# A change to a kernel

A Trainium2 kernel in raw Bass. Each change is traced through the code before it is run; then its result is given, and at the end why.

## The inputs

From the reference program:

~~~python
D_MODEL = 1024
BATCH = 1
SEQ = 256
DEPTH = 1
HEAD_DIM = 64
N_HEADS = D_MODEL // HEAD_DIM
N_HEADS_MOBA = N_HEADS // 2
N_HEADS_DIL = N_HEADS - N_HEADS_MOBA
MOBA_BLOCK = 256
MOBA_TOPK = 3
Q_BLOCK = 128
DILATED_BRANCHES = ((128, 1), (512, 4), (2048, 16))
D_FF = ((8 * D_MODEL // 3 + 255) // 256) * 256
ROPE_THETA = 10000.0
RMS_EPS = 1e-6
NEG_INF = -1e30
ATTN_SCALE = 1.0 / math.sqrt(HEAD_DIM)
kernel_name = "hybrid_moba_dilated_parallel_heads"
_drawn_inputs = setup_inputs
def setup_inputs(seed: int = 0) -> dict:
    key = jax.random.key(seed)
    ks = jax.random.split(key, 12)
    f32 = jnp.float32
    x = jax.random.normal(ks[0], (BATCH, SEQ, D_MODEL), f32)
    attn_norm = 1.0 + 0.02 * jax.random.normal(ks[1], (D_MODEL,), f32)
    w_in = jax.random.normal(ks[2], (D_MODEL, 3 * D_MODEL), f32) * D_MODEL ** -0.5
    moba_out_norm = 1.0 + 0.02 * jax.random.normal(ks[3], (N_HEADS_MOBA * HEAD_DIM,), f32)
    dil_out_norm = 1.0 + 0.02 * jax.random.normal(ks[4], (N_HEADS_DIL * HEAD_DIM,), f32)
    w_out = jax.random.normal(ks[5], (D_MODEL, D_MODEL), f32) * D_MODEL ** -0.5
    ffn_norm = 1.0 + 0.02 * jax.random.normal(ks[6], (D_MODEL,), f32)
    w_gate = jax.random.normal(ks[7], (D_MODEL, D_FF), f32) * D_MODEL ** -0.5
    w_up = jax.random.normal(ks[8], (D_MODEL, D_FF), f32) * D_MODEL ** -0.5
    w_down = jax.random.normal(ks[9], (D_FF, D_MODEL), f32) * D_FF ** -0.5
    final_norm = 1.0 + 0.02 * jax.random.normal(ks[10], (D_MODEL,), f32)
    return {"x": x, "attn_norm": attn_norm, "w_in": w_in,
            "moba_out_norm": moba_out_norm, "dil_out_norm": dil_out_norm,
            "w_out": w_out, "ffn_norm": ffn_norm, "w_gate": w_gate,
            "w_up": w_up, "w_down": w_down, "final_norm": final_norm}
def setup_inputs(seed=0):
    import zlib
    import numpy as np
    out = dict(_drawn_inputs(seed))
    spreads = {}
    factors = {'moba_out_norm': 5.565, 'dil_out_norm': 5.325, 'ffn_norm': 4.907, 'final_norm': 2.935}
    for name, (base, spread) in spreads.items():
        noise = np.random.default_rng([zlib.crc32(name.encode()), seed]).standard_normal(out[name].shape)
        drawn = base * np.exp(spread * noise) if base else spread * noise
        out[name] = __import__('jax').numpy.asarray(drawn.astype(out[name].dtype))
    for name, factor in factors.items():
        out[name] = (out[name] * factor).astype(out[name].dtype)
    return out
~~~

## The kernel

This version passes the check below.

~~~python
import concourse.bass as bass
from concourse import mybir
from contextlib import ExitStack
SEQ, D_MODEL, HEAD_DIM, D_FF = 256, 1024, 64, 2816
EPS = 1e-6
P = 128
SH = SEQ // P
KT = D_MODEL // P
NB = 512
GW = D_MODEL // 2
GH = GW // HEAD_DIM
HPAIRS = GH // 2
RING = 12
QUAD = 4
NQ = RING // QUAD
FC = 256
NCH = D_FF // FC
FT = FC // P
QKV_BLOCKS = 6 * KT
OUT_BLOCKS = KT * D_MODEL // NB
GU_BLOCKS = KT
DOWN_BLOCKS = FT * D_MODEL // NB
STEP_BLOCKS = GU_BLOCKS + DOWN_BLOCKS
FFN0 = QKV_BLOCKS + OUT_BLOCKS
STEP1 = FFN0 + GU_BLOCKS
LAG_HI, LAG_LO = 2, 4
BLOCKS = FFN0 + NCH * STEP_BLOCKS
PAIRS = BLOCKS // 2
HI0, LO0 = (STEP1 + RING - LAG_HI) // 2, (STEP1 + RING - LAG_LO) // 2
SC_TILES = 6
C_ID, C_COS, C_SIN, C_MASK = 0, P, P + SH * HEAD_DIM, P + 2 * SH * HEAD_DIM
MASK_W = P + SEQ
C_END = C_MASK + 2 * MASK_W
G_ATTN, G_MIX, G_FFN, G_END = 0, KT, 2 * KT, 3 * KT
PLAN = {
    7: [("take", 0)],
    12: [("turn", 0, 0, 0)],
    14: [("turn", 0, 0, 1)],
    15: [("take", 1)],
    20: [("turn", 0, 1, 0)],
    21: [("turn", 0, 1, 1)],
    22: [("score", 0, 0)],
    23: [("take", 2)],
    24: [("score", 0, 1)],
    25: [("probs", 0, 0)],
    26: [("probs", 0, 1), ("values", 0, 0)],
    27: [("values", 0, 1), ("score", 0, 2)],
    28: [("probs", 0, 2)],
    29: [("probs", 0, 3), ("values", 0, 2)],
    30: [("values", 0, 3)],
    31: [("probs", 0, 4), ("take", 3)],
    32: [("probs", 0, 5), ("values", 0, 4)],
    33: [("values", 0, 5)],
    34: [("oturn", 0, 0)],
    36: [("turn", 1, 0, 0)],
    37: [("turn", 1, 0, 1)],
    39: [("take", 4), ("oturn", 0, 1)],
    42: [("turn", 1, 1, 0)],
    44: [("turn", 1, 1, 1)],
    45: [("score", 1, 0)],
    47: [("score", 1, 1), ("take", 5)],
    48: [("probs", 1, 0)],
    49: [("probs", 1, 1), ("values", 1, 0)],
    50: [("values", 1, 1), ("score", 1, 2), ("probs", 1, 2)],
    51: [("probs", 1, 3), ("values", 1, 2), ("residual", 0)],
    52: [("values", 1, 3), ("oturn", 1, 0)],
    53: [("probs", 1, 4)],
    54: [("probs", 1, 5), ("values", 1, 4)],
    55: [("values", 1, 5), ("residual", 1), ("oturn", 1, 1)],
    59: [("residual", 2)],
    61: [("ffnturn", 0)],
    62: [("ffnturn", 1)],
    63: [("residual", 3)],
}
STEPS = [(i, item) for i in range(FFN0) for item in PLAN.get(i, [])]
TURNS = [item for _, item in STEPS if item[0] in ("turn", "probs", "oturn")]
BANK6 = {item: n for n, item in enumerate(TURNS)}
def attention_tile(u_tile):
    u, r = u_tile // 2, u_tile % 2
    if u == 0:
        return 0, [2 * i + r for i in range(4)], P
    return 1, [4 * (u - 1) + 2 * i + r for i in range(2)], SEQ
def build(nc, x, x_turned, weights, gains, final_norm, table, out):
    f32, f32r, bf16 = mybir.dt.float32, mybir.dt.float32r, mybir.dt.bfloat16
    ALU, ACT = mybir.AluOpType, mybir.ActivationFunctionType
    ctx = ExitStack()
    with ctx:
        def sb(name, shape, dt=f32):
            return ctx.enter_context(nc.sbuf_tensor(name, shape, dt))
        def sem(name):
            return ctx.enter_context(nc.semaphore(name))
        raw = sb("raw", [P, RING, NB])
        w_hi = sb("w_hi", [P, RING, NB], f32r)
        w_lo = sb("w_lo", [P, RING, NB], f32r)
        xs = sb("xs", [P, SH, D_MODEL])
        tab = sb("tab", [P, C_END])
        gain = sb("gain", [P, G_END])
        xT = sb("xT", [P, KT, SEQ])
        gain_out = sb("gain_out", [P, D_MODEL])
        scaled = sb("scaled", [P, 2, NB])
        x_hi = sb("x_hi", [P, KT, SEQ], f32r)
        x_lo = sb("x_lo", [P, KT, SEQ], f32r)
        o_hi = sb("o_hi", [P, KT, SEQ], f32r)
        o_lo = sb("o_lo", [P, KT, SEQ], f32r)
        qk = sb("qk", [P, 2, SH, GW])
        rot = sb("rot", [P, 2, SH, GW])
        rope_a = sb("rope_a", [P, GW])
        rope_b = sb("rope_b", [P, GW])
        vals = sb("vals", [P, 2, SH, GW])
        qkT = sb("qkT", [P, 2, 2, HPAIRS, SEQ])
        probs = sb("probs", [P, 4, NB])
        probsT = sb("probsT", [P, 2, NB])
        o_sb = sb("o_sb", [P, 2, SH, GW])
        neg_max = sb("neg_max", [P, 2, SH, GH])
        sums = sb("sums", [P, 2, SH, GH])
        rsums = sb("rsums", [P, 2, SH, GH])
        junk = sb("junk", [P, D_MODEL], bf16)
        silu = sb("silu", [P, SH, FC])
        hid = sb("hid", [P, SH, FC])
        h_hi = sb("h_hi", [P, FT * SH, P], f32r)
        h_lo = sb("h_lo", [P, FT * SH, P], f32r)
        ssq = sb("ssq", [P, 10])
        ssq2 = sb("ssq2", [P, 10])
        msq = sb("msq", [P, 10])
        rstd = sb("rstd", [P, 10])
        neg_half = sb("neg_half", [P, 10])
        bank = [ctx.enter_context(nc.psum_tensor(f"bank{i}", [P, NB], f32)) for i in range(8)]
        hidden = (h_hi[:].rearrange("p a s -> p (a s)"), h_lo[:].rearrange("p a s -> p (a s)"))
        hidden_last = (o_hi[:, 0:FT, :].rearrange("p a s -> p (a s)"), o_lo[:, 0:FT, :].rearrange("p a s -> p (a s)"))
        ident = tab[:, C_ID:C_ID + P]
        raw_full = [sem(f"raw_full{i}") for i in range(NQ)]
        in_x = [sem(f"in_x{s}") for s in range(SH)]
        in_xT = [sem(f"in_xT{j}") for j in range(KT // 2)]
        raw_first = sem("raw_first")
        in_gain = sem("in_gain")
        in_ident = sem("in_ident")
        in_tab = sem("in_tab")
        in_gout = sem("in_gout")
        hi_ready = sem("hi_ready")
        lo_ready = sem("lo_ready")
        blk_done = sem("blk_done")
        xt_pe = sem("xt_pe")
        xt_gained = sem("xt_gained")
        xt_hi = sem("xt_hi")
        xt_lo = sem("xt_lo")
        taken = sem("taken")
        rope_mul = sem("rope_mul")
        rotated = sem("rotated")
        b6_full = sem("b6_full")
        b6_free = sem("b6_free")
        scored = sem("scored")
        max_ready = sem("max_ready")
        exp_done = sem("exp_done")
        valued = sem("valued")
        rsum_ready = sem("rsum_ready")
        o_ready = sem("o_ready")
        ot_hi = sem("ot_hi")
        ot_lo = sem("ot_lo")
        sq_done = sem("sq_done")
        consts_ready = sem("consts_ready")
        msq_step = sem("msq_step")
        rstd_ready = sem("rstd_ready")
        res_done = sem("res_done")
        silu_done = sem("silu_done")
        hid_ready = sem("hid_ready")
        ht_pe = sem("ht_pe")
        ht_hi = sem("ht_hi")
        ht_lo = sem("ht_lo")
        fin_ready = sem("fin_ready")
        out_sent = sem("out_sent")
        RSTD_ORDER = ["attn", "o00", "o01", "o10", "o11", "ffn", "final"]
        rstd_count = {n: i + 1 for i, n in enumerate(RSTD_ORDER)}
        block = ctx.enter_context(nc.Block())
        @block.sync
        def _(sp):
            def load_xT(j):
                sp.dma_start(xT[:, 2 * j:2 * j + 2, :], x_turned[:, 2 * j:2 * j + 2, :]).then_inc(in_xT[j], 16)
            def quad(q, pos):
                sp.dma_start(raw[:, pos * QUAD:(pos + 1) * QUAD, :].rearrange("p b n -> p (b n)"),
                             weights[bass.ds(q, 1), :, :].rearrange("q p n -> (q p) n")).then_inc(raw_full[pos], 16)
            load_xT(0)
            sp.dma_start(raw[:, 0:2, :].rearrange("p b n -> p (b n)"), weights[0, :, 0:2 * NB]).then_inc(raw_first, 16)
            load_xT(1)
            sp.dma_start(raw[:, 2:4, :].rearrange("p b n -> p (b n)"),
                         weights[0, :, 2 * NB:4 * NB]).then_inc(raw_full[0], 16)
            load_xT(2)
            quad(1, 1)
            load_xT(3)
            quad(2, 2)
            for s in range(SH):
                sp.dma_start(xs[:, s, :], x[0, s * P:(s + 1) * P, :]).then_inc(in_x[s], 16)
            with sp.Fori(1, BLOCKS // RING) as r:
                for pos in range(NQ):
                    sp.wait_ge(lo_ready, r * (RING // 2) + (2 * pos + 2 - RING // 2))
                    quad(r * NQ + pos, pos)
            for q in range(BLOCKS // RING * NQ, BLOCKS // QUAD):
                sp.wait_ge(lo_ready, 2 * q - 4)
                quad(q, q % NQ)
            for s in range(SH):
                for n in range(2):
                    sp.wait_ge(fin_ready, 2 * s + n + 1)
                    sp.dma_start(out[0, s * P:(s + 1) * P, n * NB:(n + 1) * NB],
                                 xs[:, s, n * NB:(n + 1) * NB]).then_inc(out_sent, 16)
            sp.wait_ge(out_sent, 16 * 2 * SH)
        @block.tensor
        def _(pe):
            def three_pass(dst, a_hi, a_lo, slot, first, last):
                w1, w2 = w_hi[:, slot, :], w_lo[:, slot, :]
                pe.matmul(dst, a_hi, w1, start=first, stop=False)
                pe.matmul(dst, a_hi, w2, start=False, stop=False)
                return pe.matmul(dst, a_lo, w1, start=False, stop=last)
            def x_turn(j):
                dst = bank[4 + j]
                for a in range(2):
                    for s in range(SH):
                        kt = 2 * j + a
                        ins = pe.transpose(dst[:, a * SEQ + s * P:a * SEQ + (s + 1) * P],
                                           xs[:, s, kt * P:(kt + 1) * P], ident)
                ins.then_inc(xt_pe, 1)
            def item(it):
                kind = it[0]
                if kind == "turn":
                    _, g, qk_i, s = it
                    if it == TURNS[0]:
                        pe.wait_ge(in_ident, 16)
                    pe.wait_ge(rotated, g * 4 + qk_i * 2 + s + 1)
                    if BANK6[it]:
                        pe.wait_ge(b6_free, BANK6[it])
                    for p in range(HPAIRS):
                        ins = pe.transpose(bank[6][:, p * P:(p + 1) * P], rot[:, qk_i, s, p * P:(p + 1) * P], ident)
                    ins.then_inc(b6_full, 1)
                elif kind == "score":
                    _, g, u = it
                    pe.wait_ge(b6_free, BANK6[("turn", g, 1, 1)] + 1)
                    done = (g * 3 + u) * 2
                    if done:
                        pe.wait_ge(max_ready, done)
                    half, _, keys = attention_tile(2 * u)
                    for i in range(NB // keys):
                        for r in range(2):
                            head = attention_tile(2 * u + r)[1][i]
                            rows = slice(64 * r, 64 * r + 64)
                            ins = pe.matmul(bank[4 + r][:, i * keys:(i + 1) * keys],
                                            qkT[rows, g, 0, head // 2, half * P:(half + 1) * P],
                                            qkT[rows, g, 1, head // 2, 0:keys], start=True, stop=True)
                    ins.then_inc(scored, 1)
                elif kind == "probs":
                    _, g, t = it
                    T = g * SC_TILES + t
                    pe.wait_ge(exp_done, T + 1)
                    pe.wait_ge(b6_free, BANK6[it])
                    for i in range(NB // P):
                        ins = pe.transpose(bank[6][:, i * P:(i + 1) * P], probs[:, T % 4, i * P:(i + 1) * P], ident)
                    ins.then_inc(b6_full, 1)
                elif kind == "values":
                    _, g, t = it
                    T = g * SC_TILES + t
                    half, heads, keys = attention_tile(t)
                    pe.wait_ge(b6_free, BANK6[("probs", g, t)] + 1)
                    if t == 0:
                        pe.wait_ge(taken, 2 * (3 * g + 2) + 2)
                    if t in (0, 2) and T:
                        pe.wait_ge(o_ready, g * 2 + half)
                    kb = keys // P
                    for i, head in enumerate(heads):
                        for b in range(kb):
                            at = (i * kb + b) * P
                            ins = pe.matmul(bank[7][:, head * HEAD_DIM:(head + 1) * HEAD_DIM],
                                            probsT[:, T % 2, at:at + P],
                                            vals[:, g, b, head * HEAD_DIM:(head + 1) * HEAD_DIM],
                                            start=(b == 0), stop=(b == kb - 1))
                    ins.then_inc(valued, 1)
                elif kind == "oturn":
                    _, g, s = it
                    pe.wait_ge(o_ready, g * 2 + s + 1)
                    pe.wait_ge(b6_free, BANK6[it])
                    for k in range(KT // 2):
                        ins = pe.transpose(bank[6][:, k * P:(k + 1) * P], o_sb[:, g, s, k * P:(k + 1) * P], ident)
                    ins.then_inc(b6_full, 1)
                elif kind == "ffnturn":
                    n = it[1]
                    pe.wait_ge(res_done, 6 + 2 * (n // 2))
                    if n == 2:
                        pe.wait_ge(b6_free, len(TURNS))
                    x_turn(n)
            def qkv_block(i):
                j, k = i // KT, i % KT
                if k % 2 == 0:
                    pe.wait_ge(lo_ready, i // 2 + 1)
                if j == 0:
                    pe.wait_ge(xt_lo, k + 1)
                if j >= 2 and k == 0:
                    pe.wait_ge(taken, 2 * (j - 2) + 2)
                for s in range(SH):
                    cols = slice(s * P, (s + 1) * P)
                    ins = three_pass(bank[2 * (j % 2) + s][:], x_hi[:, k, cols], x_lo[:, k, cols], i % RING,
                                     k == 0, k == KT - 1)
                ins.then_inc(blk_done, 1)
            def out_block(i, s):
                t = i - QKV_BLOCKS
                g, n, kk = t // 8, t // 4 % 2, t % 4
                if s == 0 and kk % 2 == 0:
                    pe.wait_ge(lo_ready, i // 2 + 1)
                if n == 0 and kk == 0:
                    pe.wait_ge(ot_lo, 2 * g + s + 1)
                if kk == 0:
                    if g == 0:
                        pe.wait_ge(taken, 8 + 2 * n + s + 1)
                    else:
                        pe.wait_ge(res_done, 2 * n + s + 1)
                k, cols = g * 4 + kk, slice(s * P, (s + 1) * P)
                ins = three_pass(bank[2 * n + s][:], o_hi[:, k, cols], o_lo[:, k, cols], i % RING, kk == 0, kk == 3)
                if s == SH - 1:
                    ins.then_inc(blk_done, 1)
            for i in range(QKV_BLOCKS):
                qkv_block(i)
                for it in PLAN.get(i, []):
                    item(it)
            for i in range(QKV_BLOCKS, QKV_BLOCKS + OUT_BLOCKS // 2):
                for s in range(SH):
                    out_block(i, s)
                for it in PLAN.get(i, []):
                    item(it)
            for i in range(QKV_BLOCKS + OUT_BLOCKS // 2, FFN0, QUAD):
                for s in range(SH):
                    for b in range(QUAD):
                        out_block(i + b, s)
                        if s == SH - 1:
                            for it in PLAN.get(i + b, []):
                                item(it)
            def gate_up(pair0, k, slot, first_chunk):
                if k % 2 == 0:
                    pe.wait_ge(lo_ready, pair0 + (k // 2 + 1))
                    if first_chunk:
                        pe.wait_ge(xt_lo, KT + k // 2 + 1)
                for s in range(SH):
                    cols = slice(s * P, (s + 1) * P)
                    ins = three_pass(bank[4 + s][:], x_hi[:, k, cols], x_lo[:, k, cols], slot, k == 0, k == KT - 1)
                ins.then_inc(blk_done, 1)
            def turn_hidden(c, c_is_zero):
                pe.wait_ge(hid_ready, c * 2 + 2)
                if c_is_zero:
                    pe.wait_ge(xt_gained, 4)
                else:
                    pe.wait_ge(ht_lo, c)
                for t in range(FT):
                    for s in range(SH):
                        ins = pe.transpose(bank[6][:, (t * SH + s) * P:(t * SH + s + 1) * P],
                                           hid[:, s, t * P:(t + 1) * P], ident)
                ins.then_inc(ht_pe, 1)
            def down(c, pair0, slot0, first, last):
                for t in range(FT):
                    pe.wait_ge(lo_ready, pair0 + (t + 1))
                    if t == 0:
                        pe.wait_ge(ht_lo, c + 1)
                    for n in range(2):
                        for s in range(SH):
                            ins = three_pass(bank[2 * n + s][:], h_hi[:, t * SH + s, :], h_lo[:, t * SH + s, :],
                                             slot0 + 2 * t + n, first and t == 0, False)
                        ins.then_inc(blk_done, 1)
                    if last and t == 0:
                        turn_hidden(NCH - 1, False)
            def step(c, first=False, last=False):
                pair0 = c * (STEP_BLOCKS // 2) + (STEP1 - STEP_BLOCKS) // 2
                pe.wait_ge(hid_ready, c * 2)
                for k in range(KT):
                    gate_up(pair0, k, k, False)
                    if k == 1:
                        turn_hidden(c - 1, first)
                down(c - 1, pair0 + GU_BLOCKS // 2, GU_BLOCKS, first, last)
            pe.wait_ge(xt_gained, 2)
            for k in range(KT):
                gate_up(FFN0 // 2, k, (FFN0 + k) % RING, True)
                if k == 1:
                    item(("ffnturn", 2))
                    item(("ffnturn", 3))
            pe.wait_ge(res_done, 8)
            step(1, first=True)
            with pe.Fori(2, NCH - 1) as c:
                step(c)
            step(NCH - 1, last=True)
            pe.wait_ge(lo_ready, PAIRS)
            pe.wait_ge(ht_lo, NCH)
            for s in range(SH):
                for n in range(2):
                    for t in range(FT):
                        cols = slice((t * SH + s) * P, (t * SH + s + 1) * P)
                        ins = three_pass(bank[2 * n + s][:], hidden_last[0][:, cols], hidden_last[1][:, cols],
                                         2 * t + n, False, t == FT - 1)
                    ins.then_inc(blk_done, 1)
        @block.scalar
        def _(act):
            act.dma_start(gain[:], gains[:, :]).then_inc(in_gain, 16)
            act.dma_start(tab[:, 0:P], table[:, 0:P]).then_inc(in_ident, 16)
            act.dma_start(tab[:, P:C_END], table[:, P:C_END]).then_inc(in_tab, 16)
            def split_hi(slot, pos, quad_round, done):
                if quad_round is not None:
                    act.wait_ge(raw_full[pos], quad_round)
                if done is not None:
                    act.wait_ge(blk_done, done)
                act.activation(w_hi[:, slot:slot + 2, :], raw[:, slot:slot + 2, :], ACT.Copy).then_inc(hi_ready, 1)
            def split_pair(p):
                q = p // 2
                if p == 0:
                    act.wait_ge(raw_first, 16)
                split_hi(2 * p % RING, q % NQ, 16 * (q // NQ + 1) if p else None,
                         2 * p - 10 if p >= RING // 2 else None)
            def xt_upper(n):
                act.wait_ge(xt_gained, n + 1)
                act.activation(x_hi[:, 2 * n:2 * n + 2, :].rearrange("p k s -> p (k s)"),
                               scaled[:, n % 2, :], ACT.Copy).then_inc(xt_hi, 1)
            squared = [0]
            def sum_squares(src, width, dst):
                if squared[0]:
                    act.wait_ge(sq_done, squared[0])
                squared[0] += 1
                act.activation(junk[:, 0:width], src, ACT.Square, accum_out=dst).then_inc(sq_done, 1)
            act.wait_ge(in_gain, 16)
            for n in range(KT // 2):
                act.wait_ge(in_xT[n], 16)
                for k in (2 * n, 2 * n + 1):
                    act.activation(x_hi[:, k, :], xT[:, k, :], ACT.Copy,
                                   scale=gain[:, G_ATTN + k:G_ATTN + k + 1]).then_inc(xt_hi, 1)
                split_pair(n)
            for p in range(KT // 2, (RING - LAG_HI) // 2):
                split_pair(p)
            for s in range(SH):
                act.wait_ge(in_x[s], 16)
                sum_squares(xs[:, s, :], D_MODEL, ssq[:, s:s + 1])
            def residual_squares(n):
                for s in range(SH):
                    act.wait_ge(res_done, 4 + 2 * n + s + 1)
                    sum_squares(xs[:, s, n * NB:(n + 1) * NB], NB, (ssq2 if n else ssq)[:, 6 + s:7 + s])
            def item(it):
                kind = it[0]
                if kind == "take":
                    j = it[1]
                    g, w = j // 3, j % 3
                    act.wait_ge(blk_done, j * KT + KT)
                    act.wait_ge(rstd_ready, rstd_count["attn"])
                    for s in range(SH):
                        if w < 2:
                            if g:
                                act.wait_ge(rotated, w * 2 + s + 1)
                            dst = qk[:, w, s, :]
                        else:
                            dst = vals[:, g, s, :]
                        act.activation(dst, bank[2 * (j % 2) + s][:], ACT.Copy,
                                       scale=rstd[:, s:s + 1]).then_inc(taken, 1)
                elif kind == "turn":
                    _, g, qk_i, s = it
                    act.wait_ge(b6_full, BANK6[it] + 1)
                    act.activation(qkT[:, g, qk_i, :, s * P:(s + 1) * P],
                                   bank[6][:].rearrange("p (h s) -> p h s", h=HPAIRS), ACT.Copy,
                                   scale=1.0 if qk_i else HEAD_DIM ** -0.5).then_inc(b6_free, 1)
                elif kind == "score":
                    _, g, u = it
                    for t in (2 * u, 2 * u + 1):
                        half, heads, keys = attention_tile(t)
                        T = g * SC_TILES + t
                        act.wait_ge(max_ready, T + 1)
                        for i, head in enumerate(heads):
                            piece = probs[:, T % 4, i * keys:(i + 1) * keys]
                            ins = act.activation(piece, piece, ACT.Exp, bias=neg_max[:, g, half, head:head + 1],
                                                 scale=-1.0, accum_out=sums[:, g, half, head:head + 1])
                        ins.then_inc(exp_done, 1)
                elif kind == "oturn":
                    _, g, s = it
                    n = g * 2 + s
                    sum_squares(o_sb[:, g, s, :], GW, ssq[:, 2 + n:3 + n])
                    act.wait_ge(b6_free, BANK6[it] + 1)
                    act.activation(o_hi[:, g * 4:g * 4 + 4, s * P:(s + 1) * P],
                                   scaled[:, n % 2, :].rearrange("p (k s) -> p k s", k=4), ACT.Copy).then_inc(ot_hi, 1)
                elif kind == "residual" and it[1] == 2:
                    residual_squares(0)
                elif kind == "ffnturn":
                    xt_upper(it[1])
            for i in range(FFN0):
                if i % 2:
                    split_pair((i - 1 + RING - LAG_HI) // 2)
                for it in PLAN.get(i, []):
                    if it[0] == "oturn":
                        act.wait_ge(o_ready, it[1] * 2 + it[2] + 1)
                    item(it)
            def gated(c, done, first):
                act.wait_ge(blk_done, done)
                if first:
                    act.wait_ge(rstd_ready, rstd_count["ffn"])
                for s in range(SH):
                    if not first:
                        act.wait_ge(hid_ready, c * 2 + (s - 1))
                    act.activation(silu[:, s, :], bank[4 + s][:, 0:FC], ACT.Silu,
                                   scale=rstd[:, 6 + s:7 + s]).then_inc(silu_done, 1)
            def hidden_hi(c, dst=hidden[0]):
                act.wait_ge(ht_pe, c + 1)
                act.activation(dst, bank[6][:], ACT.Copy).then_inc(ht_hi, 1)
            split_pair(37)
            split_pair(38)
            item(("ffnturn", 2))
            item(("ffnturn", 3))
            residual_squares(1)
            split_pair(39)
            split_pair(40)
            act.dma_start(gain_out[:], final_norm.partition_broadcast(P)).then_inc(in_gout, 16)
            gated(0, STEP1, True)
            def step(c, pairs):
                def split(m):
                    if m < pairs:
                        q = (HI0 + m) // 2
                        split_hi(2 * (HI0 + m) % RING, q % NQ, c * 16 + 16 * (q // NQ),
                                 c * STEP_BLOCKS + (2 * (HI0 + m) - 10 - STEP_BLOCKS))
                split(0)
                hidden_hi(c - 1)
                for m in range(1, 4):
                    split(m)
                gated(c, c * STEP_BLOCKS + (STEP1 - STEP_BLOCKS + GU_BLOCKS), False)
                split(4)
                split(5)
            with act.Fori(1, NCH - 1) as c:
                step(c, 6)
            step(NCH - 1, PAIRS - HI0 - (NCH - 2) * STEP_BLOCKS // 2)
            hidden_hi(NCH - 1, hidden_last[0])
            for s in range(SH):
                for n in range(2):
                    act.wait_ge(res_done, 8 + 2 * s + n + 1)
                    sum_squares(xs[:, s, n * NB:(n + 1) * NB], NB, (ssq2 if n else ssq)[:, 8 + s:9 + s])
        @block.vector
        def _(dve):
            def split_lo(slot, ready):
                dve.wait_ge(hi_ready, ready)
                dve.tensor_tensor(w_lo[:, slot:slot + 2, :], raw[:, slot:slot + 2, :],
                                  w_hi[:, slot:slot + 2, :].bitcast(f32), ALU.subtract).then_inc(lo_ready, 1)
            def split_pair(p):
                split_lo(2 * p % RING, p + 1)
            def xt_scale(n):
                col = G_FFN + 2 * n
                dve.wait_ge(xt_pe, n + 1)
                if n < 2:
                    dve.wait_ge(ot_lo, n + 3)
                else:
                    dve.wait_ge(xt_lo, KT + n - 1)
                dve.tensor_tensor(scaled[:, n % 2, :].rearrange("p (k s) -> p k s", k=2),
                                  bank[4 + n][:].rearrange("p (k s) -> p k s", k=2),
                                  gain[:, col:col + 2].unsqueeze(2).to_broadcast([P, 2, SEQ]),
                                  ALU.mult).then_inc(xt_gained, 1)
            def xt_lower(n):
                dst = slice(2 * n, 2 * n + 2)
                dve.wait_ge(xt_hi, KT + n + 1)
                dve.tensor_tensor(x_lo[:, dst, :].rearrange("p k s -> p (k s)"), scaled[:, n % 2, :],
                                  x_hi[:, dst, :].bitcast(f32).rearrange("p k s -> p (k s)"),
                                  ALU.subtract).then_inc(xt_lo, 1)
            for n in range(KT // 2):
                for k in (2 * n, 2 * n + 1):
                    dve.wait_ge(xt_hi, k + 1)
                    dve.scalar_tensor_tensor(x_lo[:, k, :], xT[:, k, :], gain[:, G_ATTN + k:G_ATTN + k + 1],
                                             x_hi[:, k, :].bitcast(f32), ALU.mult, ALU.subtract).then_inc(xt_lo, 1)
                split_pair(n)
            def rotate(g, w, s):
                n = g * 4 + w * 2 + s
                src = qk[:, w, s, :].rearrange("p (h d) -> p h d", h=GH)
                swapped = qk[:, w, s, :].rearrange("p (h a d) -> p h a d", h=GH, a=2)[:, :, ::-1, :]
                cos = tab[:, C_COS + s * HEAD_DIM:C_COS + (s + 1) * HEAD_DIM]
                sin = tab[:, C_SIN + s * HEAD_DIM:C_SIN + (s + 1) * HEAD_DIM]
                dve.wait_ge(taken, 2 * (3 * g + w) + s + 1)
                if n:
                    dve.wait_ge(rotated, n)
                dve.tensor_tensor(rope_a[:].rearrange("p (h d) -> p h d", h=GH), src,
                                  cos.unsqueeze(1).to_broadcast([P, GH, HEAD_DIM]), ALU.mult).then_inc(rope_mul, 1)
                dve.tensor_tensor(rope_b[:].rearrange("p (h a d) -> p h a d", h=GH, a=2), swapped,
                                  sin.rearrange("p (a d) -> p a d", a=2).unsqueeze(1)
                                  .to_broadcast([P, GH, 2, HEAD_DIM // 2]), ALU.mult).then_inc(rope_mul, 1)
                dve.wait_ge(rope_mul, 2 * n + 2)
                if g:
                    dve.wait_ge(b6_full, BANK6[("turn", 0, w, s)] + 1)
                dve.tensor_tensor(rot[:, w, s, :], rope_a[:], rope_b[:], ALU.add).then_inc(rotated, 1)
            def item(it):
                kind = it[0]
                if kind == "take" and it[1] % 3 < 2:
                    if it[1] == 0:
                        dve.wait_ge(in_tab, 16)
                    for s in range(SH):
                        rotate(it[1] // 3, it[1] % 3, s)
                elif kind == "score":
                    _, g, u = it
                    dve.wait_ge(scored, g * 3 + u + 1)
                    for t in (2 * u, 2 * u + 1):
                        half, heads, keys = attention_tile(t)
                        T = g * SC_TILES + t
                        if T >= 4:
                            old = (("probs", 0, T - 4) if T - 4 < SC_TILES else ("probs", 1, T - 4 - SC_TILES))
                            dve.wait_ge(b6_full, BANK6[old] + 1)
                        m0 = C_MASK + g * MASK_W + half * P
                        for i, head in enumerate(heads):
                            ins = dve.tensor_tensor_reduce(
                                out=probs[:, T % 4, i * keys:(i + 1) * keys],
                                in0=bank[4 + t % 2][:, i * keys:(i + 1) * keys], in1=tab[:, m0:m0 + keys],
                                scale=-1.0, scalar=3.0e38, op0=ALU.add, op1=ALU.min,
                                accum_out=neg_max[:, g, half, head:head + 1])
                        ins.then_inc(max_ready, 1)
                elif kind == "probs":
                    T = it[1] * SC_TILES + it[2]
                    dve.wait_ge(b6_full, BANK6[it] + 1)
                    if T >= 2:
                        dve.wait_ge(valued, T - 1)
                    dve.tensor_copy(probsT[:, T % 2, :], bank[6][:]).then_inc(b6_free, 1)
                elif kind == "values" and it[2] in (1, SC_TILES - 1):
                    _, g, t = it
                    half = attention_tile(t)[0]
                    n = g * 2 + half
                    dve.wait_ge(exp_done, g * SC_TILES + t + 1)
                    dve.reciprocal(rsums[:, g, half, :], sums[:, g, half, :]).then_inc(rsum_ready, 1)
                    dve.wait_ge(valued, g * SC_TILES + t + 1)
                    dve.wait_ge(rsum_ready, n + 1)
                    dve.tensor_tensor(o_sb[:, g, half, :].rearrange("p (h d) -> p h d", h=GH),
                                      bank[7][:].rearrange("p (h d) -> p h d", h=GH),
                                      rsums[:, g, half, :].unsqueeze(2).to_broadcast([P, GH, HEAD_DIM]),
                                      ALU.mult).then_inc(o_ready, 1)
                elif kind == "oturn":
                    _, g, s = it
                    n = g * 2 + s
                    col = G_MIX + 4 * g
                    dve.wait_ge(b6_full, BANK6[it] + 1)
                    if n >= 2:
                        dve.wait_ge(ot_lo, n - 1)
                    dve.tensor_tensor(scaled[:, n % 2, :].rearrange("p (k s) -> p k s", k=4),
                                      bank[6][:].rearrange("p (k s) -> p k s", k=4),
                                      gain[:, col:col + 4].unsqueeze(2).to_broadcast([P, 4, P]),
                                      ALU.mult).then_inc(b6_free, 1)
                    dve.wait_ge(ot_hi, n + 1)
                    dve.tensor_tensor(o_lo[:, g * 4:g * 4 + 4, s * P:(s + 1) * P],
                                      scaled[:, n % 2, :].rearrange("p (k s) -> p k s", k=4),
                                      o_hi[:, g * 4:g * 4 + 4, s * P:(s + 1) * P].bitcast(f32),
                                      ALU.subtract).then_inc(ot_lo, 1)
                elif kind == "residual":
                    g, n = it[1] // 2, it[1] % 2
                    dve.wait_ge(blk_done, QKV_BLOCKS + 8 * g + 4 * n + 4)
                    for s in range(SH):
                        dve.wait_ge(rstd_ready, rstd_count[f"o{g}{s}"])
                        if g:
                            dve.wait_ge(res_done, 2 * n + s + 1)
                        cols = xs[:, s, n * NB:(n + 1) * NB]
                        dve.scalar_tensor_tensor(cols, bank[2 * n + s][:], rstd[:, 2 + 2 * g + s:3 + 2 * g + s], cols,
                                                 ALU.mult, ALU.add).then_inc(res_done, 1)
                elif kind == "ffnturn":
                    xt_scale(it[1])
                    xt_lower(it[1])
            for i in range(FFN0):
                if i % 2:
                    split_pair((i - 1 + RING - LAG_LO) // 2)
                for it in PLAN.get(i, []):
                    item(it)
            def multiply(c):
                for s in range(SH):
                    dve.wait_ge(silu_done, c * 2 + (s + 1))
                    dve.scalar_tensor_tensor(hid[:, s, :], bank[4 + s][:, FC:2 * FC], rstd[:, 6 + s:7 + s],
                                             silu[:, s, :], ALU.mult, ALU.mult).then_inc(hid_ready, 1)
            def hidden_lo(c, parts=hidden):
                dve.wait_ge(ht_hi, c + 1)
                dve.tensor_tensor(parts[1], bank[6][:], parts[0].bitcast(f32), ALU.subtract).then_inc(ht_lo, 1)
            split_pair(36)
            split_pair(37)
            item(("ffnturn", 2))
            item(("ffnturn", 3))
            split_pair(38)
            split_pair(39)
            multiply(0)
            def step(c, pairs):
                def split(m):
                    if m < pairs:
                        split_lo(2 * (LO0 + m) % RING, c * (STEP_BLOCKS // 2) + (LO0 + m + 1 - STEP_BLOCKS // 2))
                split(0)
                hidden_lo(c - 1)
                for m in range(1, 4):
                    split(m)
                multiply(c)
                split(4)
                split(5)
            with dve.Fori(1, NCH - 1) as c:
                step(c, 6)
            step(NCH - 1, PAIRS - LO0 - (NCH - 2) * STEP_BLOCKS // 2)
            hidden_lo(NCH - 1, hidden_last)
            for s in range(SH):
                for n in range(2):
                    cols = xs[:, s, n * NB:(n + 1) * NB]
                    dve.wait_ge(blk_done, BLOCKS - 4 + 2 * s + n + 1)
                    dve.tensor_tensor(cols, bank[2 * n + s][:], cols, ALU.add).then_inc(res_done, 1)
            dve.wait_ge(in_gout, 16)
            for s in range(SH):
                dve.wait_ge(rstd_ready, rstd_count["final"] + s)
                for n in range(2):
                    cols = xs[:, s, n * NB:(n + 1) * NB]
                    dve.scalar_tensor_tensor(cols, cols, rstd[:, 8 + s:9 + s], gain_out[:, n * NB:(n + 1) * NB],
                                             ALU.mult, ALU.mult).then_inc(fin_ready, 1)
        @block.gpsimd
        def _(pool):
            pool.memset(neg_half[:], -0.5).then_inc(consts_ready, 1)
            pool.wait_ge(consts_ready, 1)
            made = [0]
            def link(ins):
                made[0] += 1
                ins.then_inc(msq_step, 1)
                pool.wait_ge(msq_step, made[0])
            def inverse_rms(cols, width, squares, parts):
                pool.wait_ge(sq_done, squares)
                c = slice(*cols)
                src = ssq[:, c]
                if parts == 2:
                    link(pool.tensor_tensor(ssq[:, c], ssq[:, c], ssq2[:, c], ALU.add))
                link(pool.tensor_scalar(msq[:, c], src, 1.0 / width, EPS, ALU.mult, ALU.add))
                pool.tensor_tensor(rstd[:, c], msq[:, c], neg_half[:, c], ALU.pow).then_inc(rstd_ready, 1)
            inverse_rms((0, 2), D_MODEL, 2, 1)
            for n in range(4):
                inverse_rms((2 + n, 3 + n), GW, 3 + n, 1)
            inverse_rms((6, 8), D_MODEL, 10, 2)
            for s in range(SH):
                inverse_rms((8 + s, 9 + s), D_MODEL, 12 + 2 * s, 2)
def kernel(**inputs):
    import numpy as np
    import concourse.bacc as bacc
    from concourse.bass_utils import run_bass_kernel_spmd
    table = np.zeros((P, C_END), np.float32)
    table[:, C_ID:C_ID + P] = np.eye(P)
    inv_freq = np.float32(10000.0) ** (-np.arange(0, HEAD_DIM, 2, dtype=np.float32) / np.float32(HEAD_DIM))
    ang = np.arange(SEQ, dtype=np.float32)[:, None] * inv_freq[None, :].astype(np.float32)
    half = HEAD_DIM // 2
    for s in range(SH):
        a = ang[s * P:(s + 1) * P]
        c0, s0 = C_COS + s * HEAD_DIM, C_SIN + s * HEAD_DIM
        table[:, c0:c0 + half] = table[:, c0 + half:c0 + HEAD_DIM] = np.cos(a)
        table[:, s0 + half:s0 + HEAD_DIM] = np.sin(a)
        table[:, s0:s0 + half] = -np.sin(a)
    t, k = np.arange(SEQ)[:, None], np.arange(SEQ)[None, :]
    rel = t - k
    seen = [(rel >= 0).astype(int), sum(((rel >= 0) & (rel <= w) & (rel % d == 0)).astype(int)
                                        for w, d in ((128, 1), (512, 4), (2048, 16)))]
    for g in range(2):
        m = np.where(seen[g] > 0, np.log(np.maximum(seen[g], 1)), -1e30).astype(np.float32)
        m0 = C_MASK + g * MASK_W
        table[:, m0:m0 + P] = m[:P, :P]
        table[:, m0 + P:m0 + MASK_W] = m[P:, :]
    nc = bacc.Bacc("TRN2", target_bir_lowering=False, num_devices=1)
    get = {n: np.ascontiguousarray(a) for n, a in inputs.items()}
    def quads(w):
        return [np.concatenate(list(w[i:i + QUAD]), axis=1) for i in range(0, len(w), QUAD)]
    loads = []
    for j in range(6):
        c0 = (j % 3) * D_MODEL + (j // 3) * GW
        loads += quads(get["w_in"][:, c0:c0 + NB].reshape(KT, P, NB))
    for g in range(2):
        for n in range(2):
            loads += quads(get["w_out"][g * GW:(g + 1) * GW, n * NB:(n + 1) * NB].reshape(4, P, NB))
    def gate_up(c):
        cols = slice(c * FC, (c + 1) * FC)
        return quads(np.concatenate([get["w_gate"][:, cols], get["w_up"][:, cols]], axis=1).reshape(KT, P, NB))
    def down(c):
        w = get["w_down"][c * FC:(c + 1) * FC].reshape(FT, P, 2, NB).transpose(0, 2, 1, 3)
        return quads(w.reshape(FT * 2, P, NB))
    loads += gate_up(0)
    for c in range(1, NCH):
        loads += gate_up(c) + down(c - 1)
    loads += down(NCH - 1)
    x = get["x"]
    x_turned = x[0].T.reshape(KT, P, SEQ).transpose(1, 0, 2)
    gains = np.concatenate([get[n].reshape(-1, P) for n in ("attn_norm", "moba_out_norm", "dil_out_norm",
                                                            "ffn_norm")]).T
    arrays, args = {}, []
    for name, a in (("x", x), ("x_turned", x_turned), ("weights", np.stack(loads)), ("gains", gains),
                    ("final_norm", get["final_norm"]), ("table", table)):
        a = arrays[f"in_{name}"] = np.ascontiguousarray(a)
        args.append(nc.dram_tensor(f"in_{name}", a.shape, mybir.dt.from_np(a.dtype), kind="ExternalInput").ap())
    args.append(nc.dram_tensor("out_0", (1, SEQ, D_MODEL), mybir.dt.float32, kind="ExternalOutput").ap())
    build(nc, *args)
    r = run_bass_kernel_spmd(nc, [arrays], core_ids=[0])
    return r.results[0]["out_0"]
~~~

## The check

Each version is built for the chip and then run in the instruction-level simulator with its race detector on. The run must end, and the outputs must be finite and agree with the reference within bounds. A version can fail by a data race, a semaphore race, a deadlock, NaN or inf, wrong values, a read of memory that it has not written, or a refusal by the build. The simulator fills memory that was never written with NaN and refuses most reads of bytes that still belong to an earlier tile. The race detector takes semaphore waits and drains, with what follows from them, as order. Queue order serves between TensorE's matmuls and transposes, except in the row-tile case below; on another engine it does not order a compute instruction's write after an earlier compute instruction's read, whatever the distance. It also counts as data races, when nothing orders them, two engines on one PSUM bank and 32-partition quadrant, reads included; two matmuls from different row tiles of one tiling mode into one bank and quadrant; and two Pool instructions in which different Q7 cores both read or both write the same 16 partitions, the cores being counted from each operand's start partition. A wait on an engine's compute instruction covers its earlier compute instructions. Most reads of SBUF or PSUM bytes last written under another tensor's name are refused, padding included.

## Change 1, to the kernel above

~~~diff
--- before.py
+++ after.py
@@ -58,15 +58,16 @@
     42: [("turn", 1, 1, 0)],
     44: [("turn", 1, 1, 1)],
     45: [("score", 1, 0)],
-    47: [("score", 1, 1), ("take", 5)],
-    48: [("probs", 1, 0)],
-    49: [("probs", 1, 1), ("values", 1, 0)],
-    50: [("values", 1, 1), ("score", 1, 2), ("probs", 1, 2)],
-    51: [("probs", 1, 3), ("values", 1, 2), ("residual", 0)],
-    52: [("values", 1, 3), ("oturn", 1, 0)],
-    53: [("probs", 1, 4)],
-    54: [("probs", 1, 5), ("values", 1, 4)],
-    55: [("values", 1, 5), ("residual", 1), ("oturn", 1, 1)],
+    46: [("score", 1, 1)],
+    47: [("take", 5), ("probs", 1, 0)],
+    48: [("probs", 1, 1), ("score", 1, 2), ("values", 1, 0)],
+    49: [("values", 1, 1), ("probs", 1, 2)],
+    50: [("probs", 1, 3), ("values", 1, 2)],
+    51: [("values", 1, 3), ("residual", 0), ("probs", 1, 4)],
+    52: [("oturn", 1, 0)],
+    53: [("probs", 1, 5), ("values", 1, 4)],
+    54: [("values", 1, 5)],
+    55: [("residual", 1), ("oturn", 1, 1)],
     59: [("residual", 2)],
     61: [("ffnturn", 0)],
     62: [("ffnturn", 1)],
@@ -140,7 +141,6 @@
         lo_ready = sem("lo_ready")
         blk_done = sem("blk_done")
         xt_pe = sem("xt_pe")
-        xt_gained = sem("xt_gained")
         xt_hi = sem("xt_hi")
         xt_lo = sem("xt_lo")
         taken = sem("taken")
@@ -328,19 +328,15 @@
                         if s == SH - 1:
                             for it in PLAN.get(i + b, []):
                                 item(it)
-            def gate_up(pair0, k, slot, first_chunk):
-                if k % 2 == 0:
-                    pe.wait_ge(lo_ready, pair0 + (k // 2 + 1))
-                    if first_chunk:
-                        pe.wait_ge(xt_lo, KT + k // 2 + 1)
-                for s in range(SH):
-                    cols = slice(s * P, (s + 1) * P)
-                    ins = three_pass(bank[4 + s][:], x_hi[:, k, cols], x_lo[:, k, cols], slot, k == 0, k == KT - 1)
-                ins.then_inc(blk_done, 1)
+            def gate_up(k, s, slot):
+                cols = slice(s * P, (s + 1) * P)
+                ins = three_pass(bank[4 + s][:], x_hi[:, k, cols], x_lo[:, k, cols], slot, k == 0, k == KT - 1)
+                if s == SH - 1:
+                    ins.then_inc(blk_done, 1)
             def turn_hidden(c, c_is_zero):
                 pe.wait_ge(hid_ready, c * 2 + 2)
                 if c_is_zero:
-                    pe.wait_ge(xt_gained, 4)
+                    pe.wait_ge(xt_lo, 2 * KT)
                 else:
                     pe.wait_ge(ht_lo, c)
                 for t in range(FT):
@@ -362,18 +358,35 @@
                         turn_hidden(NCH - 1, False)
             def step(c, first=False, last=False):
                 pair0 = c * (STEP_BLOCKS // 2) + (STEP1 - STEP_BLOCKS) // 2
-                pe.wait_ge(hid_ready, c * 2)
-                for k in range(KT):
-                    gate_up(pair0, k, k, False)
-                    if k == 1:
+                for h in range(2):
+                    for s in range(SH):
+                        if h == 0:
+                            pe.wait_ge(hid_ready, c * 2 + (s - 1))
+                        for k in range(QUAD * h, QUAD * h + QUAD):
+                            if s == 0 and k % 2 == 0:
+                                pe.wait_ge(lo_ready, pair0 + (k // 2 + 1))
+                            gate_up(k, s, k)
+                    if h == 0:
                         turn_hidden(c - 1, first)
                 down(c - 1, pair0 + GU_BLOCKS // 2, GU_BLOCKS, first, last)
-            pe.wait_ge(xt_gained, 2)
-            for k in range(KT):
-                gate_up(FFN0 // 2, k, (FFN0 + k) % RING, True)
+            def first_chunk(k, s):
+                if s == 0:
+                    if k % 2 == 0:
+                        pe.wait_ge(lo_ready, FFN0 // 2 + k // 2 + 1)
+                    pe.wait_ge(xt_lo, KT + k + 1)
+                if k == 0 and s == 1:
+                    pe.wait_ge(xt_lo, KT + 4)
+                gate_up(k, s, (FFN0 + k) % RING)
+            pe.wait_ge(xt_lo, KT + 2)
+            for k in range(QUAD):
+                for s in range(SH):
+                    first_chunk(k, s)
                 if k == 1:
                     item(("ffnturn", 2))
                     item(("ffnturn", 3))
+            for s in range(SH):
+                for k in range(QUAD, KT):
+                    first_chunk(k, s)
             pe.wait_ge(res_done, 8)
             step(1, first=True)
             with pe.Fori(2, NCH - 1) as c:
@@ -405,10 +418,12 @@
                     act.wait_ge(raw_first, 16)
                 split_hi(2 * p % RING, q % NQ, 16 * (q // NQ + 1) if p else None,
                          2 * p - 10 if p >= RING // 2 else None)
-            def xt_upper(n):
-                act.wait_ge(xt_gained, n + 1)
-                act.activation(x_hi[:, 2 * n:2 * n + 2, :].rearrange("p k s -> p (k s)"),
-                               scaled[:, n % 2, :], ACT.Copy).then_inc(xt_hi, 1)
+            def ffn_turn(n):
+                act.wait_ge(xt_pe, n + 1)
+                for a in range(2):
+                    k = 2 * n + a
+                    act.activation(x_hi[:, k, :], bank[4 + n][:, a * SEQ:(a + 1) * SEQ], ACT.Copy,
+                                   scale=gain[:, G_FFN + k:G_FFN + k + 1]).then_inc(xt_hi, 1)
             squared = [0]
             def sum_squares(src, width, dst):
                 if squared[0]:
@@ -474,14 +489,14 @@
                 elif kind == "residual" and it[1] == 2:
                     residual_squares(0)
                 elif kind == "ffnturn":
-                    xt_upper(it[1])
+                    ffn_turn(it[1])
             for i in range(FFN0):
-                if i % 2:
-                    split_pair((i - 1 + RING - LAG_HI) // 2)
                 for it in PLAN.get(i, []):
                     if it[0] == "oturn":
                         act.wait_ge(o_ready, it[1] * 2 + it[2] + 1)
                     item(it)
+                if i % 2:
+                    split_pair((i - 1 + RING - LAG_HI) // 2)
             def gated(c, done, first):
                 act.wait_ge(blk_done, done)
                 if first:
@@ -532,23 +547,13 @@
                                   w_hi[:, slot:slot + 2, :].bitcast(f32), ALU.subtract).then_inc(lo_ready, 1)
             def split_pair(p):
                 split_lo(2 * p % RING, p + 1)
-            def xt_scale(n):
-                col = G_FFN + 2 * n
-                dve.wait_ge(xt_pe, n + 1)
-                if n < 2:
-                    dve.wait_ge(ot_lo, n + 3)
-                else:
-                    dve.wait_ge(xt_lo, KT + n - 1)
-                dve.tensor_tensor(scaled[:, n % 2, :].rearrange("p (k s) -> p k s", k=2),
-                                  bank[4 + n][:].rearrange("p (k s) -> p k s", k=2),
-                                  gain[:, col:col + 2].unsqueeze(2).to_broadcast([P, 2, SEQ]),
-                                  ALU.mult).then_inc(xt_gained, 1)
-            def xt_lower(n):
-                dst = slice(2 * n, 2 * n + 2)
-                dve.wait_ge(xt_hi, KT + n + 1)
-                dve.tensor_tensor(x_lo[:, dst, :].rearrange("p k s -> p (k s)"), scaled[:, n % 2, :],
-                                  x_hi[:, dst, :].bitcast(f32).rearrange("p k s -> p (k s)"),
-                                  ALU.subtract).then_inc(xt_lo, 1)
+            def ffn_turn(n):
+                dve.wait_ge(xt_hi, KT + 2 * n + 2)
+                for a in range(2):
+                    k = 2 * n + a
+                    dve.scalar_tensor_tensor(x_lo[:, k, :], bank[4 + n][:, a * SEQ:(a + 1) * SEQ],
+                                             gain[:, G_FFN + k:G_FFN + k + 1], x_hi[:, k, :].bitcast(f32),
+                                             ALU.mult, ALU.subtract).then_inc(xt_lo, 1)
             for n in range(KT // 2):
                 for k in (2 * n, 2 * n + 1):
                     dve.wait_ge(xt_hi, k + 1)
@@ -642,13 +647,12 @@
                         dve.scalar_tensor_tensor(cols, bank[2 * n + s][:], rstd[:, 2 + 2 * g + s:3 + 2 * g + s], cols,
                                                  ALU.mult, ALU.add).then_inc(res_done, 1)
                 elif kind == "ffnturn":
-                    xt_scale(it[1])
-                    xt_lower(it[1])
+                    ffn_turn(it[1])
             for i in range(FFN0):
+                for it in PLAN.get(i, []):
+                    item(it)
                 if i % 2:
                     split_pair((i - 1 + RING - LAG_LO) // 2)
-                for it in PLAN.get(i, []):
-                    item(it)
             def multiply(c):
                 for s in range(SH):
                     dve.wait_ge(silu_done, c * 2 + (s + 1))
~~~

### Trace

1. The diff, hunk by hunk.
 - PLAN 46–55: order of score, probs, values, take and oturn for g=1, and of residual 0 and 1. Touches banks 4–7, `probs`, `probsT`, BANK6 numbers.
 - `xt_gained` removed.
 - PE `gate_up(k, s, slot)`: increment at s==1 only, waits moved to callers.
 - `turn_hidden`: the `c_is_zero` wait becomes `xt_lo` ≥ 16.
 - PE `step`: halves of four k, s outer. New `first_chunk`.
 - ACT and DVE `ffn_turn`: read bank[4+n] directly, write `x_hi` and `x_lo`, and `scaled` is unused there.
 - ACT and DVE loops to FFN0: `split_pair` moves after the items.

2. New PLAN: are BANK6 numbers consistent? TURNS is derived from PLAN, and every engine walks the same lists. The g=1 order after the turns is probs 0,1,2,3,4, oturn(1,0), probs 5, oturn(1,1). Each PE write waits `b6_free` ≥ its own number, each reader waits `b6_full` ≥ number+1. Consistent.

3. Scores. score(1,1) at 46 waits `max_ready` 8 (T=6,7, DVE item 45). score(1,2) at 48 waits 10 (T=8,9, DVE item 46). DVE's T=10,11 reuse probs slots 2,3 and wait for `b6_full` of probs(1,0) and probs(1,1), both before score(1,2) on PE. PE issues probs(1,1) then score(1,2) with no need of values(1,0). Could DVE block? Its probs(1,1) copy waits `valued` ≥ 6, reached by group 0. No cycle. Each r keeps its row tile and its bank 4+r.

4. Values. values(1,0) at 48 waits `taken` 12. Take 5 on ACT at 47 waits `blk_done` 48, and PE runs block 47 before the items of 47. probs(1,2) copy (T=8) waits `valued` 7; PE ran values(1,0) at 48. T=9 needs 8 (values(1,1) at 49), T=10 needs 9 (values(1,2) at 50), T=11 needs 10 (values(1,3) at 51). Each precedes on PE. values(1,2) waits `o_ready` 3, made by DVE at item 49 from `exp_done` 8 and `valued` 8.

5. Does probsT slot 0 survive oturn(1,0) between probs(1,4) at 51 and values(1,4) at 53? The oturn copy goes to `scaled`, and T=11 writes slot 1. It survives. values(1,4) waits BANK6 of probs(1,4)+1, already exceeded.

6. Residuals and oturns. residual 0 at 51 waits `blk_done` 52: block 51 finishes before PE's items. residual 1 at 55 waits 56: block 55 likewise. oturn(1,0): PE waits `o_ready` 3; DVE waits `ot_lo` 1 for `scaled` slot 0, then ACT's `ot_hi`; ACT first does its squares and waits `b6_free`. oturn(1,1) waits `o_ready` 4, from DVE at 54 with `exp_done` 12 (ACT at 48) and `valued` 12. Block 56 then waits `ot_lo` 3 and 4. The squares order for Pool is unchanged: 5th and 6th.

7. Splits after items: does a ring pair arrive too late? ACT at odd i splits pair (i+9)/2 after `blk_done` i-1; DVE splits (i+7)/2. Before item i, DVE has finished pair (i+5)/2, while PE at i needs pair i//2. At i=7: DVE holds pair 6, PE needs 3. At i=31: 18 against 15. In the quads, item 61 comes after s=0 of block 63, needing `lo_ready` 32; DVE holds 34 after i=59. DVE's pair at i was split by ACT at i-2, before ACT's items of i. ACT's pair p overwrites slots of blocks 2p-12 and 2p-11 under `blk_done` 2p-10. No cycle.

8. `ffn_turn`. ACT waits `xt_pe` n+1, reads bank 4+n twice, increments `xt_hi` to 8+2n+2. DVE waits `xt_hi` ≥ KT+2n+2, so both ACT reads end before its read of the same bank. Was DVE's removed `xt_pe` wait needed? ACT's wait carries it. Removed `ot_lo` and `xt_lo` waits guarded `scaled`, no longer touched. `gain` was waited for by ACT at the start and reaches DVE via `xt_hi`. One PSUM input, fp32; outputs f32r in SBUF: legal. The formula matches the initial `x_hi`/`x_lo` split. The old `x_hi` readers (blocks to 47) finished before `xt_pe`, which follows `res_done`; DVE's `x_lo` write is ordered the same way.

9. First chunk. PE waits `xt_lo` 10: DVE has left bank 4, so s=0 may write. Does s=1 write bank 5 while DVE reads it? `if k == 0 and s == 1` waits 12, both reads of ffn_turn(1). After k=1, ffnturn 2 writes bank 6 after `res_done` 8 and `b6_free` len(TURNS); bank 7's reader ended by `o_ready` 4.

10. Progress there. After i=63, `hi_ready` is 37 and `lo_ready` 36. ACT pair 37 needs `blk_done` 64, pair 38 needs 66 (k=0,1): available with `xt_lo` 12 and `lo_ready` 33. ACT then does ffnturn 2,3; DVE splits 36,37 then does its part. PE s=0, k=4..7 needs `xt_lo` 13..16 and `lo_ready` 35, 36: held. ACT pair 39 needs 68 (k=3), pair 40 needs 70: s=1 of blocks 68,69, after all of s=0, whose needs are met. gated(0) waits 72 and the ffn rstd (10 squares: 2+4+2+2).

11. step(1). s=0 waits `hid_ready` 1, multiply(0) s=0 finished with bank 4, and ACT's silu before it via `silu_done`. s=1 waits 2 for bank 5. pair0=36: k=0,2,4,6 need 37..40; DVE's pair 39 gives 40. turn_hidden(0) waits `xt_lo` 16, so ACT and DVE have left bank 6. ACT pair 41 needs 72, then hidden_hi(0), pairs 42..44 need 74,76,78; 78 needs s=1 k=5, after s=0 k=7, which needs only 40. Closed. gated(1) waits 80. Pair 46 needs 82: down t=0, with `lo_ready` 41.

12. Middle c=5: `hid_ready` 9 then 10; pair0=60 needs 61..64; DVE's step 4 ends at pair 63, count 64. Last c=10: pair0=90 needs 91..94, and step 9 ends at 94. ACT has 3 pairs left (95..97), with `blk_done` 180, 182, 184; DVE 4 (94..97). down needs 95,96, and the tail waits 98.

13. Other reuse. multiply(c) overwrites `hid` after silu, which waits for k=7, issued after turn_hidden; a wait on an engine's compute instruction covers its earlier compute instructions. `h_hi` is rewritten after split(0)'s wait, count 84 for c=2, which covers down(0). In `w_hi`/`w_lo`, `blk_done` at s==1 follows both readings of a block. Accumulation with interleaved k stays in two separate banks; as the Trainium skill's PSUM page says, `first_mm` clears only its own bank and quadrants, so groups in banks 4 and 5 do not disturb each other.

14. Leftovers: no printed use of `xt_gained` remains, and `gate_up` has only callers with the new signature. `c * 2 + (s - 1)` is a form ACT already uses in its loop.

15. No fault found. The riskiest new access is PE's bank 5 write in the first chunk against DVE's direct PSUM read, closed by `pe.wait_ge(xt_lo, KT + 4)`; next is the moved ring splitting, closed by the counts of step 7. The forecast is a pass.

Verdict before the run: it passes the check (chance of passing: 93 in 100).

### Result

The version passed the check.

## Why change 1 passed

A near version failed with a data race:

~~~text
PsumBankConflict: PSUM bank conflict (core 0): DVE READ(bank4) and the earlier Activation READ(bank4) both use PSUM bank 4, partitions 0-31, and nothing orders them: the earlier instruction is Activation instruction #112 and engine DVE is only synchronized with Activation instructions through #111.
Prior Instruction I-1450 : ACT Activation out=[dt.float32r@x_hi_set+256:[[2048, 128], [1, 256]]] in=[dt.float32@bank4_set+256:[[512, 128], [1, 256]], 0, dt.float32@gain_set+17:[[24, 128], [1, 1]], 0] func=ActivationFunctionType.Copy  update:S[xt_hi]++1
[cut]
~~~

From that version to this one:

~~~diff
--- before.py
+++ after.py
@@ -549,7 +549,7 @@
                 split_lo(2 * p % RING, p + 1)
             def ffn_turn(n):
+                dve.wait_ge(xt_hi, KT + 2 * n + 2)
                 for a in range(2):
                     k = 2 * n + a
-                    dve.wait_ge(xt_hi, KT + k + 1)
                     dve.scalar_tensor_tensor(x_lo[:, k, :], bank[4 + n][:, a * SEQ:(a + 1) * SEQ],
                                              gain[:, G_FFN + k:G_FFN + k + 1], x_hi[:, k, :].bitcast(f32),
~~~

The easiest place to break is the new `ffn_turn`. ACT and DVE now both read `bank[4 + n]` straight from PSUM, where DVE alone used to read it, into `scaled`. ACT reads the bank twice, for columns 0–255 and 256–511, and increments `xt_hi` after each read. `dve.wait_ge(xt_hi, KT + 2 * n + 2)` stands before DVE's loop, so for n=0 it asks for 10, a value that exists only after ACT's second read.

The near version waited inside the loop with `KT + k + 1`. That gives 9 for k=0, which ACT's first read meets. DVE could then read the first half of bank 4 while ACT read the second. The message names that pair: the ACT read is `bank4_set+256` with `gain_set+17`, which is k=1, as ACT instruction #112, and DVE is synchronized through #111 only.

The columns are disjoint and both accesses are reads. The check's rule still counts two engines on one bank and quadrant, reads included. The PSUM page says the same of trn2: ScalarE-read with VectorE-read collides even at disjoint columns.

Later writers of these banks are held too. PE waits for `KT + 2` before it accumulates in bank 4 and `KT + 4` before bank 5; no version without those waits was run.

The trace in hindsight. The forecast was right. Step 8 decided it: "both ACT reads end before its read of the same bank" is exactly what the near version lacked. Recounted: `xt_hi` reaches 10, 12, 14 and 16 for n=0 to 3. The ring counts also hold: `pair0` is 36, 60 and 90, ACT has 3 pairs left and DVE 4, and `PAIRS` is 98. Step 15 ranked PE's write to bank 5 as riskiest; the near run failed at the DVE read that step 8 had closed. The pass settles in the simulator the doubts about the moved `split_pair` calls and the reordered PLAN. No step rested on left-out lines.

To carry over. When a change makes a second engine read a PSUM bank directly, check that its first read waits for the other engine's last access to the whole bank and quadrant, not just for the columns it needs.
